# A change to a kernel

A Trainium2 kernel in raw Bass. Each change is traced through the code before it is run; then its result is given, and at the end why.

## The inputs

From the reference program:

~~~python
D_MODEL = 2048
BATCH = 1
SEQ = 512
DEPTH = 2
PLE_DIM = 256
N_HEADS = 16
Q_LORA = 512
KV_LORA = 512
QK_NOPE = 128
QK_ROPE = 64
QK_HEAD = QK_NOPE + QK_ROPE
V_HEAD = 128
ATT_WIDTH = N_HEADS * V_HEAD
ROPE_THETA = 10000.0
Q_BLOCK = 128
CONV_WIDTH = D_MODEL
CONV_K = 3
CONV_GROUPS = 16
N_MIXERS = 2
N_MLA = (DEPTH + 1) // 2
N_CONV = DEPTH // 2
EPS = 1e-6
kernel_name = "hybrid_mla_shortconv_ple"
_drawn_inputs = setup_inputs
def setup_inputs(seed: int = 0) -> dict:
    key = jax.random.key(seed)
    ks = jax.random.split(key, 24)
    nrm = lambda k, shape, fan: jax.random.normal(k, shape, jnp.float32) * (fan ** -0.5)
    gain = lambda k, shape: 1.0 + 0.05 * jax.random.normal(k, shape, jnp.float32)
    x = jax.random.normal(ks[0], (BATCH, SEQ, D_MODEL), jnp.float32)
    p = jax.random.normal(ks[1], (DEPTH, BATCH, SEQ, PLE_DIM), jnp.float32)
    offset = jax.random.randint(ks[2], (BATCH, 1), 0, 1024, dtype=jnp.int32)
    positions = offset + jnp.arange(SEQ, dtype=jnp.int32)[None, :]
    norm_g = gain(ks[3], (DEPTH, D_MODEL))
    a_w_in = nrm(ks[4], (N_MLA, D_MODEL, Q_LORA + KV_LORA + QK_ROPE + ATT_WIDTH), D_MODEL)
    a_q_norm_g = gain(ks[5], (N_MLA, Q_LORA))
    a_kv_norm_g = gain(ks[6], (N_MLA, KV_LORA))
    a_w_q_up = nrm(ks[7], (N_MLA, Q_LORA, N_HEADS * QK_HEAD), Q_LORA)
    a_w_kv_up = nrm(ks[8], (N_MLA, KV_LORA, N_HEADS * (QK_NOPE + V_HEAD)), KV_LORA)
    a_qn_g = gain(ks[9], (N_MLA, QK_HEAD))
    a_kn_g = gain(ks[10], (N_MLA, QK_HEAD))
    a_w_out = nrm(ks[11], (N_MLA, ATT_WIDTH, D_MODEL), ATT_WIDTH)
    b_w_in = nrm(ks[12], (N_CONV, D_MODEL, 4 * CONV_WIDTH), D_MODEL)
    b_conv_w = nrm(ks[13], (N_CONV, CONV_K, CONV_WIDTH), CONV_K)
    b_w_out = nrm(ks[14], (N_CONV, CONV_WIDTH, D_MODEL), CONV_WIDTH)
    ple_w_proj = nrm(ks[15], (DEPTH, PLE_DIM, D_MODEL), PLE_DIM)
    ple_norm_g = gain(ks[16], (DEPTH, D_MODEL))
    ple_w_gate = nrm(ks[17], (DEPTH, D_MODEL, D_MODEL), D_MODEL)
    ple_b_gate = 0.02 * jax.random.normal(ks[18], (DEPTH, D_MODEL), jnp.float32)
    return {"x": x, "p": p, "positions": positions, "norm_g": norm_g,
            "a_w_in": a_w_in, "a_q_norm_g": a_q_norm_g, "a_kv_norm_g": a_kv_norm_g,
            "a_w_q_up": a_w_q_up, "a_w_kv_up": a_w_kv_up, "a_qn_g": a_qn_g, "a_kn_g": a_kn_g,
            "a_w_out": a_w_out, "b_w_in": b_w_in, "b_conv_w": b_conv_w, "b_w_out": b_w_out,
            "ple_w_proj": ple_w_proj, "ple_norm_g": ple_norm_g, "ple_w_gate": ple_w_gate,
            "ple_b_gate": ple_b_gate}
def setup_inputs(seed=0):
    import zlib
    import numpy as np
    out = dict(_drawn_inputs(seed))
    spreads = {}
    factors = {'a_q_norm_g': 8.0,
     'a_kv_norm_g': 8.0,
     'a_qn_g': 8.0,
     'a_kn_g': 8.0,
     'ple_b_gate': 64.0,
     'ple_norm_g': 5.997}
    for name, (base, spread) in spreads.items():
        noise = np.random.default_rng([zlib.crc32(name.encode()), seed]).standard_normal(out[name].shape)
        drawn = base * np.exp(spread * noise) if base else spread * noise
        out[name] = __import__('jax').numpy.asarray(drawn.astype(out[name].dtype))
    for name, factor in factors.items():
        out[name] = (out[name] * factor).astype(out[name].dtype)
    return out
~~~

## The kernel

This version passes the check below. Parts that the changes do not touch are left out, as marked.

~~~python
from contextlib import ExitStack
import numpy as np
import concourse.bass as bass
import concourse.mybir as mybir
F32 = mybir.dt.float32
F32R = mybir.dt.float32r
I32 = mybir.dt.int32
ALU = mybir.AluOpType
ACT = mybir.ActivationFunctionType
AX = mybir.AxisListType
P = 128
D = 2048
T = 512
KT = D // P
TT = T // P
PLE = 256
PLE_KT = PLE // P
HEADS = 16
PAIRS = HEADS // 2
LORA = 512
LT = LORA // P
NOPE, ROPE, VH = 128, 64, 128
# ... lines 23 to 28 left out
RING = 8
# ... lines 30 to 38 left out
FIRST_SLOT = {}
# ... lines 40 to 53 left out
S_AT = {3: 0, 2: 512, 0: 896, 1: 1024}
PT_AT = {0: 0, 1: 512, 3: 896, 2: 1024}
J_GROUPS = ((3,), (2, 0), (1,))
J_ORDER = tuple(j for group in J_GROUPS for j in group)
PACKED = P * TT * (TT + 1) // 2
PT_PARTS = ((0, 512), (512, 1024), (1024, PACKED))
def build(nc, A, out):
    ctx = ExitStack()
    with ctx:
# ... lines 63 to 80 left out
        U = overlay("region_u", [("U_hi", [P, KT, T], F32R), ("U_lo", [P, KT, T], F32R)],
                    [("e0_raw", [P, KT, T], F32)])
        V = overlay("region_v", [("V_hi", [P, KT, T], F32R), ("V_lo", [P, KT, T], F32R)],
# ... lines 84 to 89 left out
        S = overlay("region_s",
# ... lines 91 to 97 left out
        gates = sb("gates", [P, 2, T])
        rnorm = sb("rnorm", [P, 3, T])
        cols = sb("cols", [P, NCOLS])
        ident = sb("ident", [P, P])
# ... lines 102 to 123 left out
        U_hi, U_lo, V_hi, V_lo = U["U_hi"], U["U_lo"], V["V_hi"], V["V_lo"]
        tile_a, tile_b, tile_c, tile_d = S["tile_a"], S["tile_b"], S["tile_c"], S["tile_d"]
        squares, total = S["squares"], S["total"]
        q_raw, kv_raw = S["q_raw"], V["kv_raw"]
        heads4 = q_raw[:].rearrange("p t (h f) -> p t h f", h=2)
        keys4 = kv_raw[:, :, 0:2 * NOPE].rearrange("p t (h f) -> p t h f", h=2)
# ... lines 130 to 136 stand in the diff
        weights_hi = sem("weights_hi")
        weights_split = sem("weights_split")
        weights_used = sem("weights_used")
# ... lines 140 to 152 left out
        st_aout = Stage("aout", KT, None)
        st_ple0 = Stage("ple0", KT, st_aout)
        st_conv = Stage("conv", 4 * KT, st_ple0)
        st_bout = Stage("bout", KT, st_conv)
        st_ple1 = Stage("ple1", KT, st_bout)
# ... lines 158 to 162 left out
        proj_done, proj_copied, proj_raw = sem("proj_done"), sem("proj_copied"), sem("proj_raw")
        ss_added, var_k_ready, rstd_k_ready = sem("ss_added"), sem("var_k_ready"), sem("rstd_k_ready")
        var_q_ready, scale_q_ready = sem("var_q_ready"), sem("scale_q_ready")
        k_scaled, rope_terms, q_roped = sem("k_scaled"), sem("rope_terms"), sem("q_roped")
        heads_turned, heads_hi, heads_split = sem("heads_turned"), sem("heads_hi"), sem("heads_split")
# ... lines 168 to 171 left out
        pv_done, y_ready, y_hi_done, y_split = sem("pv_done"), sem("y_ready"), sem("y_hi_done"), sem("y_split")
# ... lines 173 to 185 left out
        out_a, out_b = Out("aout"), Out("bout")
        ple_a, ple_b = Ple("ple0"), Ple("ple1")
# ... lines 188 to 191 left out
        SQ_X, SQ_C, SQ_E0 = 0, KT, KT + 2 * LT
        SQ_H2, SQ_E1 = SQ_E0 + KT, SQ_E0 + 2 * KT
# ... lines 194 to 197 left out
        def col(name, n=0, width=1):
            at = COLS[name]
            if isinstance(n, int):
                return cols[:, at + n:at + n + width]
            return cols[:, bass.ds(n + at, width)]
        def f32(ap):
            return ap.bitcast(F32)
# ... lines 205 to 235 left out
        def _(sp):
            for name, slots, width in STAGES:
                src, s0 = A["w_" + name], FIRST_SLOT[name]
# ... lines 239 to 294 left out
        def _(pe):
# ... lines 296 to 300 left out
            def dense_tile(st, n, adv, t, mov_hi, mov_lo, moving_ready=None):
# ... lines 302 to 306 left out
                for q in range(SPT):
                    s0 = st.slot + SPT * t + q
                    pe.wait_ge(weights_split, adv + (s0 + 1))
                    for b in range(KPS):
# ... lines 311 to 314 left out
                        mm = split_mm(banks[:, t, :], (w_hi[:, s0 % RING, w], w_lo[:, s0 % RING, w],
# ... lines 316 to 325 left out
            def sum_features(stat, sq_to, row, bank):
# ... lines 327 to 329 left out
                pe.matmul(banks[:, bank, :], ones[:], total[:, row, :], start=True, stop=True).then_inc(stat_done, 1)
# ... lines 331 to 333 left out
            for q in range(RING):
                s0 = FIRST_SLOT["kr"] + q
                pe.wait_ge(weights_split, s0 + 1)
                for b in range(KT // RING):
                    k = q * (KT // RING) + b
                    w = slice(b * ROPE, (b + 1) * ROPE)
                    mm = split_mm(banks[0:ROPE, KR_BANK, :], (w_hi[:, s0 % RING, w], w_lo[:, s0 % RING, w],
                                                              U_hi[:, k, :], U_lo[:, k, :]), k == 0, k == KT - 1)
                mm.then_inc(weights_used, 1)
            def turn_kr():
                pe.wait_ge(kr_scaled, 1)
                for t in range(TT):
                    mm = pe.transpose(banks[:, KR_TURN_BANK, t * ROPE:(t + 1) * ROPE],
                                      tile_a[0:ROPE, 0, t * P:(t + 1) * P], ident[0:ROPE, 0:ROPE])
                mm.then_inc(kr_turned, 1)
                sum_features(STAT_KV, SQ_C + LT, 0, STAT_BANK)
                sum_features(STAT_Q, SQ_C + 2 * LT, 1, STAT_BANK + 1)
            dense(st_gate, U_hi, U_lo, None, {0: turn_kr})
            c_hi, c_lo = V["c_hi"], V["c_lo"]
            kT_hi, kT_lo, qT_hi, qT_lo = V["kT_hi"], V["kT_lo"], V["qT_hi"], V["qT_lo"]
            v_hi, v_lo, probs, pT_hi, pT_lo = S["v_hi"], S["v_lo"], S["probs"], S["pT_hi"], S["pT_lo"]
            def project(p, t, part):
                if part == 1:
                    pe.wait_ge(proj_raw, p * 8 + (t + 1))
                width, c0 = (512, 0) if part == 0 else (QW, LT)
                for k in range(LT):
                    s0 = FIRST_SLOT["qkv"] + 4 * part + k
                    if t == 0:
                        pe.wait_ge(weights_split, p * RING + (s0 + 1))
                    tok = slice(t * P, (t + 1) * P)
                    mm = split_mm(banks[:, t, 0:width],
                                  (c_hi[:, c0 + k, tok], c_lo[:, c0 + k, tok],
                                   w_hi[:, s0 % RING, 0:width], w_lo[:, s0 % RING, 0:width]), k == 0, k == LT - 1)
                    if t == TT - 1:
# ... lines 368 to 397 stand in the diff
                    n = (j + 1) * P
                    dst = scores[:, S_AT[j]:S_AT[j] + n]
                    q, r = slice(j * P, (j + 1) * P), slice(h * ROPE, (h + 1) * ROPE)
                    pe.matmul(dst, qT_hi[:, h, q], kT_hi[:, h, 0:n], start=True, stop=False)
# ... lines 402 to 407 stand in the diff
                        mm.then_inc(scores_done, 1)
            def turn_probs(p, h):
                pe.wait_ge(probs_ready, p * 8 + 4 * (h + 1))
                for group in ((0,), (1, 3), (2,)):
                    for k in group:
                        for j in range(k, TT):
                            at = PT_AT[k] + (j - k) * P
                            mm = pe.transpose(scores[:, at:at + P], probs[:, S_AT[j] + k * P:S_AT[j] + (k + 1) * P],
                                              ident[:])
                    mm.then_inc(probs_turned, 1)
            def weigh_values(p, first, h, parts=((1, 0), (2, 1), (2, 3), (3, 2))):
# ... lines 419 to 422 left out
                for part, k in parts:
                    pe.wait_ge(pT_split, p * 6 + (3 * h + part))
                    src = slice(PT_AT[k], PT_AT[k] + (TT - k) * P)
                    mm = split_mm(banks[:, O_BANK, k * P:], (v_hi[:, k, h * VH:(h + 1) * VH], v_lo[:, k, h * VH:(h + 1) * VH],
                                                             pT_hi[:, src], pT_lo[:, src]), k == 0, k == 2)
                    if k == 2:
                        mm.then_inc(pv_done, 1)
            def attend(p, first, last):
                score(p, first, 0)
                if not last:
# ... lines 433 to 435 left out
                if not last:
                    project(p + 1, 3, 0)
                weigh_values(p, first, 0)
                score(p, first, 1)
                if not last:
                    for t in range(3):
# ... lines 442 to 457 stand in the diff
                pe.wait_ge(st_gate.taken, KT - TT + t + 1)
# ... lines 459 to 470 stand in the diff
            def embed(ple, stage, sq0):
                pe.wait_ge(ple.p_split, PLE_KT)
                for n in range(KT):
                    s0 = FIRST_SLOT[stage] + n // 2
                    if n % 2 == 0:
                        pe.wait_ge(weights_split, s0 + 1)
                    if n >= 4:
                        pe.wait_ge(squared, sq0 + n - 3)
                    for k in range(PLE_KT):
                        at = (n % 2) * PLE_KT * P + k * P
                        mm = split_mm(banks[:, 4 + n % 4, :], (w_hi[:, s0 % RING, at:at + P], w_lo[:, s0 % RING, at:at + P],
                                                               S["p_hi"][:, k, :], S["p_lo"][:, k, :]),
                                      k == 0, k == PLE_KT - 1)
                    mm.then_inc(weights_used if n % 2 else ple.e_done, 1)
            pe.wait_ge(y_ready, HEADS)
            embed(ple_a, "e0", SQ_E0)
            dense(st_ple0, V_hi, V_lo, out_a.h_split, {0: lambda: sum_features(STAT_E0, SQ_E0 + KT, 0, STAT_BANK)})
            dense(st_conv, U_hi, U_lo, ple_a.u_split,
                  {0: lambda: sum_features(STAT_H2, SQ_H2 + KT, 1, STAT_BANK)})
            dense(st_bout, V_hi, V_lo, yc_split)
# ... lines 491 to 493 left out
        def _(act):
            def root(stat, bank):
                act.wait_ge(stat_done, stat + 1)
                act.activation(rnorm[:, STAT_AT[stat], :], banks[:, bank, :], ACT.Sqrt,
                               bias=eps_col[:, 0:1], scale=1.0 / STAT_OF[stat]).then_inc(root_done, 1)
# ... lines 499 to 540 left out
            def gate_turn(i, first, last):
                for t in range(4):
# ... lines 543 to 546 left out
                    act.dma_start(gate_dram[i * 4 + t], gates[:, t % 2, :]).then_inc(gate_saved[t % 2], 16)
# ... lines 548 to 550 left out
            kT_hi, qT_hi = V["kT_hi"], V["qT_hi"]
            v_hi, probs, pT_hi = S["v_hi"], S["probs"], S["pT_hi"]
            def load_gate(head, side):
                act.dma_start(gates[:, side, :], gate_dram[head]).then_inc(gate_loaded[side], 16)
            def take(p, first, t, part):
                bank = banks[:, t, :]
                if t < TT - 1:
                    act.wait_ge(proj_done, p * 2 * (TT - 1) + ((TT - 1) * part + t + 1))
                else:
                    act.wait_ge(weights_used, p * RING + (FIRST_SLOT["qkv"] + 4 * (part + 1)))
                if part == 0:
                    if t == 0 and not first:
                        act.wait_ge(v_split, p)
                    act.activation(kv_raw[:, t, :], bank, ACT.Copy).then_inc(proj_copied, 1)
                    act.wait_ge(proj_copied, p * 8 + (t + 1))
                    for h in range(2):
                        mm = act.activation(bank[:, h * NOPE:(h + 1) * NOPE], bank[:, h * NOPE:(h + 1) * NOPE],
                                            ACT.Square, accum_out=ss_k[:, t, h:h + 1])
                else:
                    act.activation(q_raw[:, t, :], bank[:, 0:QW], ACT.Copy).then_inc(proj_copied, 1)
                    act.wait_ge(proj_copied, p * 8 + (TT + t + 1))
                    for h in range(2):
# ... lines 573 to 584 stand in the diff
            def exponent(p, h):
                for n, j in enumerate(J_ORDER):
                    s = slice(S_AT[j], S_AT[j] + (j + 1) * P)
                    act.wait_ge(shift_ready, p * 8 + (4 * h + n + 1))
                    act.activation(probs[:, s], scores[:, s], ACT.Exp, bias=shift[:, j:j + 1],
                                   scale=scale_q[:, j, h:h + 1], accum_out=row_sum[:, j:j + 1]).then_inc(exp_done, 1)
            def probs_round(p, h, parts=(0, 1, 2)):
                for n in parts:
                    a, b = PT_PARTS[n]
                    act.wait_ge(probs_turned, p * 6 + (3 * h + n + 1))
                    act.activation(pT_hi[:, a:b], scores[:, a:b], ACT.Copy).then_inc(pT_hi_done, 1)
            def y_round(p, h):
                act.wait_ge(y_ready, p * 2 + (h + 1))
                act.activation(U_hi[:, p * 2 + h, :], gates[:, h, :], ACT.Copy).then_inc(y_hi_done, 1)
            def attend(p, first, last):
                nxt = FIRST_SLOT["qkv"] + RING + 4
                exponent(p, 0)
                if not first:
                    act.wait_ge(y_split, p * 2)
                    load_gate(p * 2 + 1, 1)
                if not last:
                    for t in range(3):
                        take(p + 1, False, t, 0)
                probs_round(p, 0)
                split_slots(slot_hi, nxt, p * RING, 2)
                if not last:
# ... lines 611 to 613 left out
                if not last:
                    split_slots(slot_hi, nxt + 4, p * RING, 4)
                exponent(p, 1)
                if not last:
                    act.wait_ge(y_split, p * 2 + 1)
# ... lines 619 to 634 stand in the diff
            for side in range(2):
                act.wait_ge(gate_saved[side], 16 * KT // 2)
            for side in range(2):
                load_gate(side, side)
            for t in range(TT):
                take(0, True, t, 0)
            split_slots(slot_hi, FIRST_SLOT["qkv"] + RING, 0, 4)
# ... lines 642 to 653 stand in the diff
                act.dma_start(tile_a[:, half, :], src[n]).then_inc(o.res_loaded[half], 16)
            def output(st, o, src, dst_hi):
                load_res(o, src, 0, 0)
                load_res(o, src, 1, 1)
                def turn(i, first, last):
                    for t in range(4):
                        split_slots(slot_hi, st.slot + RING + SPT * t, i * 16, SPT)
                        act.wait_ge(st.taken, i * 4 + (t + 1))
                        act.activation(dst_hi[:, i * 4 + t, :], tile_b[:, t % 2, :], ACT.Copy).then_inc(o.h_hi, 1)
                        if not (last and t >= 2):
                            load_res(o, src, i * 4 + (t + 2), t % 2)
                loop(act, KT // 4, turn)
            def embed(ple, layer, stage, e_raw, sq0):
                act.dma_start(gates[:], A["p"][layer].rearrange("k p n -> p k n")).then_inc(ple.p_loaded, 16)
                act.wait_ge(ple.p_loaded, 16)
                for k in range(PLE_KT):
                    act.activation(S["p_hi"][:, k, :], gates[:, k, :], ACT.Copy).then_inc(ple.p_hi, 1)
                for n in range(KT):
                    if n % 2:
                        act.wait_ge(weights_used, FIRST_SLOT[stage] + n // 2 + 1)
                    else:
                        act.wait_ge(ple.e_done, n // 2 + 1)
                    act.wait_ge(summed, sq0 + n - 1)
                    act.activation(e_raw[:, n, :], banks[:, 4 + n % 4, :], ACT.Copy)
                    act.activation(squares[:, n % 2, :], banks[:, 4 + n % 4, :], ACT.Square).then_inc(squared, 1)
                    if n % 2:
                        slot_hi(FIRST_SLOT[stage] + RING + n // 2)
            def gated(st, ple, stat, layer, dst_dram, sq0):
                root_at = stat
                def turn(i, first, last):
                    for t in range(4):
                        split_slots(slot_hi, st.slot + RING + SPT * t, i * 16, SPT)
                        if first and t == 0:
                            root(root_at, STAT_BANK)
                        tile_done(act, st, i, t)
                        if not (first and t < 2):
                            act.wait_ge(ple.h_ready, i * 4 + (t - 1))
                        act.activation(tile_a[:, t % 2, :], banks[:, t, :], ACT.Sigmoid,
                                       bias=col(f"pleb{layer}", i * 4 + t)).then_inc(st.taken, 1)
                        act.wait_ge(ple.h_ready, i * 4 + (t + 1))
                        act.dma_start(dst_dram[i * 4 + t], tile_d[:, t % 2, :]).then_inc(ple.stored[t % 2], 16)
                        if layer == 0:
                            act.activation(U_hi[:, i * 4 + t, :], tile_d[:, t % 2, :], ACT.Copy,
                                           scale=col("norm1", i * 4 + t)).then_inc(ple.u_hi, 1)
                            act.wait_ge(summed, i * 4 + (sq0 + t - 1))
                            act.activation(squares[:, t % 2, :], tile_d[:, t % 2, :], ACT.Square).then_inc(squared, 1)
                loop(act, KT // 4, turn)
            output(st_aout, out_a, A["x"], V_hi)
            embed(ple_a, 0, "e0", U["e0_raw"], SQ_E0)
            gated(st_ple0, ple_a, STAT_E0, 0, h2_dram, SQ_H2)
            def conv_turn(i, first, last):
                for t in range(4):
                    split_slots(slot_hi, st_conv.slot + RING + SPT * t, i * 16, SPT)
                    if first and t == 0:
                        root(STAT_H2, STAT_BANK)
                    if t == 2:
                        act.wait_ge(st_conv.taken, i * 4 + 3)
                        act.activation(tile_b[:, 0, :], tile_b[:, 0, :], ACT.Silu).then_inc(silu_done, 1)
                act.wait_ge(conv_ready, i + 1)
                act.activation(V_hi[:, i, :], tile_c[:, 0, :], ACT.Copy).then_inc(yc_hi, 1)
            loop(act, KT, conv_turn)
            for half in range(2):
                act.wait_ge(ple_a.stored[half], 16 * KT // 2)
            output(st_bout, out_b, h2_dram, U_hi)
            embed(ple_b, 1, "e1", V["e1_raw"], SQ_E1)
            gated(st_ple1, ple_b, STAT_E1, 1, out, None)
            for half in range(2):
                act.wait_ge(ple_b.stored[half], 16 * KT // 2)
        @block.vector
        def _(dve):
            def add_square(at, row, first, parity):
                dve.wait_ge(squared, at + 1)
                if first:
                    dve.tensor_copy(total[:, row, :], squares[:, parity, :]).then_inc(summed, 1)
                else:
                    dve.wait_ge(summed, at)
                    dve.tensor_tensor(total[:, row, :], total[:, row, :], squares[:, parity, :], ALU.add).then_inc(
# ... lines 731 to 738 left out
            x_raw = V["x_raw"]
            dve.wait_ge(cols_loaded, 32)
            for c in range(KT // 4):
                slot_lo(c)
                dve.wait_ge(x_loaded[c], 16)
                for k in range(4 * c, 4 * c + 4):
                    dve.wait_ge(u_hi, k + 1)
                    dve.scalar_tensor_tensor(U_lo[:, k, :], x_raw[:, k, :], col("norm0", k), f32(U_hi[:, k, :]),
                                             ALU.mult, ALU.subtract).then_inc(u_split, 1)
# ... lines 748 to 775 left out
            def angles():
                two_pi = 2 * np.pi
                parts, rest = [], two_pi
                for bits in (5, 13, 21):
                    part = float(np.floor(rest * 2.0 ** bits) / 2.0 ** bits)
# ... lines 781 to 791 left out
                for s in range(2):
# ... lines 793 to 796 left out
                    src = ang
                    for part in parts:
                        step(dve.scalar_tensor_tensor(r, turns, -part, src, ALU.mult, ALU.add))
                        src = r
# ... lines 801 to 853 left out
            kT_hi, kT_lo, qT_hi, qT_lo = V["kT_hi"], V["kT_lo"], V["qT_hi"], V["qT_lo"]
            swapped, k_rope = S["swapped"], S["k_rope"]
            q_tail = heads4[:, :, :, NOPE:]
            def k_variance(p):
                dve.wait_ge(proj_raw, p * 8 + 4)
# ... lines 859 to 861 left out
                dve.tensor_scalar(var_k[:], ss_sum[:], 1.0 / QKH, EPS, ALU.mult, ALU.add).then_inc(var_k_ready, 1)
            def scale_keys(p):
                dve.wait_ge(rstd_k_ready, p + 1)
                r = rstd_k[:].unsqueeze(3)
                dve.tensor_tensor(keys4, keys4, r.to_broadcast([P, TT, 2, NOPE]), ALU.mult)
                dve.tensor_tensor(k_rope[:], kr_rot[:].unsqueeze(2).to_broadcast([P, TT, 2, ROPE]),
                                  r.to_broadcast([P, TT, 2, ROPE]), ALU.mult).then_inc(k_scaled, 1)
            def rotate_queries(p, part):
                tok, at = (slice(0, TT - 1) if part == 0 else slice(TT - 1, TT)), p * 4 + 2 * part
                n = tok.stop - tok.start
                tail, swap = q_tail[:, tok], swapped[:, tok]
                dve.wait_ge(proj_copied, p * 8 + (TT + tok.stop))
                for a, b in ((slice(0, HALF), slice(HALF, ROPE)), (slice(HALF, ROPE), slice(0, HALF))):
                    ins = dve.tensor_tensor(swap[:, :, :, a], tail[:, :, :, b],
                                            tables[:, 0, 1, tok, a].unsqueeze(2).to_broadcast([P, n, 2, HALF]), ALU.mult)
                ins.then_inc(rope_terms, 1)
                dve.wait_ge(rope_terms, at + 1)
                dve.tensor_tensor(tail, tail, tables[:, 0, 0, tok, :].unsqueeze(2).to_broadcast([P, n, 2, ROPE]),
                                  ALU.mult).then_inc(rope_terms, 1)
                dve.wait_ge(rope_terms, at + 2)
                dve.tensor_tensor(swap, swap, tail, ALU.add).then_inc(q_roped, 1)
# ... lines 883 to 894 stand in the diff
                for n, group in enumerate(J_GROUPS):
                    dve.wait_ge(scores_done, p * 6 + (3 * h + n + 1))
# ... lines 897 to 900 left out
                    for j in group:
                        dve.scalar_tensor_tensor(shift[:, j:j + 1], peak[:, j:j + 1], -1.0, scale_q[:, j, h:h + 1],
                                                 ALU.mult, ALU.mult).then_inc(shift_ready, 1)
            def normalise(p, h):
                for n, j in enumerate(J_ORDER):
# ... lines 906 to 910 left out
                    dve.tensor_scalar(probs[:, s], probs[:, s], row_inv[:, j:j + 1], None, ALU.mult).then_inc(
                        probs_ready, 1)
            def probs_rest(p, h, parts=(0, 1, 2)):
                for n in parts:
                    a, b = PT_PARTS[n]
                    dve.wait_ge(pT_hi_done, p * 6 + (3 * h + n + 1))
                    dve.tensor_tensor(pT_lo[:, a:b], scores[:, a:b], f32(pT_hi[:, a:b]), ALU.subtract).then_inc(
                        pT_split, 1)
            def gate_head(p, h):
                dve.wait_ge(pv_done, p * 2 + (h + 1))
                dve.wait_ge(gate_loaded[h], p * 16 + 16)
                dve.tensor_tensor(gates[:, h, :], banks[:, O_BANK, :], gates[:, h, :], ALU.mult).then_inc(y_ready, 1)
            def attend(p, first, last):
# ... lines 924 to 926 left out
                probs_rest(p, 0)
                split_slots(slot_lo, nxt, p * RING, 2)
                if not last:
# ... lines 930 to 932 left out
                if not last:
                    scale_keys(p + 1)
                    slot_lo(nxt + 4, p * RING)
                peaks(p, 1)
# ... lines 937 to 953 stand in the diff
            k_variance(0)
# ... lines 955 to 967 stand in the diff
                    for t in range(4):
                        n = i * 4 + t
                        split_slots(slot_lo, st.slot + RING + SPT * t, i * 16, SPT)
                        tile_done(dve, st, i, t)
                        dve.wait_ge(o.res_loaded[t % 2], i * 32 + 16 * (t // 2 + 1))
                        dve.tensor_tensor(tile_b[:, t % 2, :], banks[:, t, :], tile_a[:, t % 2, :], ALU.add).then_inc(
                            st.taken, 1)
                        dve.wait_ge(o.h_hi, n + 1)
                        dve.tensor_tensor(dst_lo[:, n, :], tile_b[:, t % 2, :], f32(dst_hi[:, n, :]),
                                          ALU.subtract).then_inc(o.h_split, 1)
                loop(dve, KT // 4, turn)
            def embed(ple, stage, sq0):
                for k in range(PLE_KT):
                    dve.wait_ge(ple.p_hi, k + 1)
                    dve.tensor_tensor(S["p_lo"][:, k, :], gates[:, k, :], f32(S["p_hi"][:, k, :]),
                                      ALU.subtract).then_inc(ple.p_split, 1)
                for n in range(KT):
                    add_square(sq0 + n, 0, n == 0, n % 2)
                    if n % 2:
                        slot_lo(FIRST_SLOT[stage] + RING + n // 2)
            def gated(st, ple, stat, layer, h_hi, h_lo, e_raw, sq0):
                def turn(i, first, last):
                    for t in range(4):
                        n = i * 4 + t
                        half = t % 2
                        split_slots(slot_lo, st.slot + RING + SPT * t, i * 16, SPT)
                        if first and t == 0:
                            invert(stat)
                        dve.scalar_tensor_tensor(tile_b[:, half, :], e_raw[:, n, :], col(f"pleg{layer}", n), R(stat),
                                                 ALU.mult, ALU.mult).then_inc(ple.e_normed, 1)
                        dve.tensor_tensor(tile_c[:, half, :], f32(h_hi[:, n, :]), f32(h_lo[:, n, :]), ALU.add).then_inc(
                            ple.h_joined, 1)
                        dve.wait_ge(st.taken, n + 1)
                        dve.wait_ge(ple.e_normed, n + 1)
                        dve.tensor_tensor(tile_b[:, half, :], tile_a[:, half, :], tile_b[:, half, :], ALU.mult).then_inc(
                            ple.gated, 1)
                        dve.wait_ge(ple.gated, n + 1)
                        dve.wait_ge(ple.h_joined, n + 1)
                        if not (first and t < 2):
                            dve.wait_ge(ple.stored[half], i * 32 + 16 * (t // 2))
                            if layer == 0:
                                dve.wait_ge(squared, i * 4 + (sq0 + t - 1))
                        dve.tensor_tensor(tile_d[:, half, :], tile_b[:, half, :], tile_c[:, half, :], ALU.add).then_inc(
                            ple.h_ready, 1)
                        if layer == 0:
                            dve.wait_ge(ple.u_hi, n + 1)
                            dve.scalar_tensor_tensor(U_lo[:, n, :], tile_d[:, half, :], col("norm1", n),
                                                     f32(U_hi[:, n, :]), ALU.mult, ALU.subtract).then_inc(ple.u_split, 1)
                            add_square(i * 4 + (sq0 + t), 1, first and t == 0, half)
                loop(dve, KT // 4, turn)
            output(st_aout, out_a, V_hi, V_lo)
            embed(ple_a, "e0", SQ_E0)
            gated(st_ple0, ple_a, STAT_E0, 0, V_hi, V_lo, U["e0_raw"], SQ_H2)
            conv_in = S["conv_in"]
            dve.memset(conv_in[:, 0:TAPS - 1], 0.0).then_inc(pad_zero, 1)
            taps = [tile_a[:, 0, :], tile_a[:, 1, :], tile_c[:, 1, :]]
            def conv_turn(i, first, last):
                r, r2 = R(STAT_H2), rnorm[:, R_SQUARE, :]
                for t in range(4):
                    split_slots(slot_lo, st_conv.slot + RING + SPT * t, i * 16, SPT)
                    if first and t == 0:
                        invert(STAT_H2)
                        dve.tensor_tensor(r2, r, r, ALU.mult).then_inc(rnorm_sq, 1)
# ... lines 1031 to 1033 left out
                    ps = banks[:, t, :]
                    if t == 0:
                        dve.tensor_tensor(tile_a[:, 0, :], ps, r2, ALU.mult).then_inc(st_conv.taken, 1)
                    elif t == 1:
                        dve.wait_ge(st_conv.taken, i * 4 + 1)
                        dve.tensor_tensor(conv_in[:, TAPS - 1:], ps, tile_a[:, 0, :], ALU.mult).then_inc(
                            st_conv.taken, 1)
                        dve.wait_ge(st_conv.taken, i * 4 + 2)
                        dve.tensor_scalar(taps[1], conv_in[:, 2:], col("conv", i * TAPS + 2), None,
                                          ALU.mult).then_inc(tap_done, 1)
                        dve.wait_ge(tap_done, i * 3 + 1)
                        dve.scalar_tensor_tensor(taps[2], conv_in[:, 1:T + 1], col("conv", i * TAPS + 1), taps[1],
                                                 ALU.mult, ALU.add).then_inc(tap_done, 1)
                        dve.wait_ge(tap_done, i * 3 + 2)
                        dve.scalar_tensor_tensor(taps[1], conv_in[:, 0:T], col("conv", i * TAPS), taps[2],
                                                 ALU.mult, ALU.add).then_inc(tap_done, 1)
                    elif t == 2:
                        dve.tensor_tensor(tile_b[:, 0, :], ps, r, ALU.mult).then_inc(st_conv.taken, 1)
                    else:
                        dve.tensor_tensor(tile_b[:, 1, :], ps, r, ALU.mult).then_inc(st_conv.taken, 1)
                        dve.wait_ge(silu_done, i + 1)
                        dve.wait_ge(tap_done, i * 3 + 3)
                        dve.tensor_tensor(taps[2], tile_b[:, 0, :], taps[1], ALU.mult).then_inc(conv_part, 1)
                        dve.wait_ge(conv_part, i + 1)
                        dve.wait_ge(st_conv.taken, i * 4 + 4)
                        dve.tensor_tensor(tile_c[:, 0, :], tile_b[:, 1, :], taps[2], ALU.mult).then_inc(conv_ready, 1)
                dve.wait_ge(yc_hi, i + 1)
                dve.tensor_tensor(V_lo[:, i, :], tile_c[:, 0, :], f32(V_hi[:, i, :]), ALU.subtract).then_inc(yc_split, 1)
            loop(dve, KT, conv_turn)
            output(st_bout, out_b, U_hi, U_lo)
            embed(ple_b, "e1", SQ_E1)
            gated(st_ple1, ple_b, STAT_E1, 1, U_hi, U_lo, V["e1_raw"], None)
def _tiles(w):
    k, n = w.shape
    return np.ascontiguousarray(
        w.reshape(k // SLOT, KPS, P, n // P, P).transpose(3, 0, 2, 1, 4).reshape(-1, P, SLOT))
# ... lines 1070 to 1105 left out
def kernel(**inputs):
# ... lines 1107 to 1110 left out
    A = {k: nc.dram_tensor("in_" + k, v.shape, mybir.dt.from_np(v.dtype), kind="ExternalInput").ap() for k, v in arrays.items()}
# ... lines 1112 to 1115 left out
~~~

## The check

Each version is built for the chip and then run in the instruction-level simulator with its race detector on. The run must end, and the outputs must be finite and agree with the reference within bounds. A version can fail by a data race, a semaphore race, a deadlock, NaN or inf, wrong values, a read of memory that it has not written, or a refusal by the build. The simulator fills memory that was never written with NaN and refuses most reads of bytes that still belong to an earlier tile. The race detector takes semaphore waits and drains, with what follows from them, as order. Queue order serves between TensorE's matmuls and transposes, except in the row-tile case below; on another engine it does not order a compute instruction's write after an earlier compute instruction's read, whatever the distance. It also counts as data races, when nothing orders them, two engines on one PSUM bank and 32-partition quadrant, reads included; two matmuls from different row tiles of one tiling mode into one bank and quadrant; and two Pool instructions in which different Q7 cores both read or both write the same 16 partitions, the cores being counted from each operand's start partition. A wait on an engine's compute instruction covers its earlier compute instructions. Most reads of SBUF or PSUM bytes last written under another tensor's name are refused, padding included.

## Change 1, to the kernel above

~~~diff
--- before.py
+++ after.py
@@ -130,7 +130,9 @@
         banks = ctx.enter_context(nc.psum_tensor("banks", [P, 8, 512], F32))
         scores = banks[:, 4:7, :].rearrange("p b n -> p (b n)")
         STAT_BANK, KR_BANK, KR_TURN_BANK, O_BANK = 4, 6, 7, 7
-        TURN_BANK = (0, 1, 2, 0, 1, 3)
+        TURN_BANK = (0, 1, 2, 0, 3, 1)
+        TURN_ROW = (0, 1, 2, 0, 2, 1)
+        TURN_GAIN = ("kn", "kn", None, "qn", None, "qn")
         gate_dram = nc.dram_tensor("gate_spill", [KT, P, T], F32, kind="Internal").ap()
         h2_dram = nc.dram_tensor("h2_spill", [KT, P, T], F32, kind="Internal").ap()
         raw_loaded = [sem(f"raw_loaded{i}") for i in range(RAW)]
@@ -368,30 +370,32 @@
                         mm.then_inc(weights_used, 1)
                 if t < TT - 1:
                     mm.then_inc(proj_done, 1)
-            def turn_heads(p, part, g):
-                if part == 0:
-                    if g == 0:
-                        pe.wait_ge(k_scaled, p + 1)
-                    pe.wait_ge(proj_raw, p * 8 + (g + 5))
-                elif g < 2:
-                    if g == 0:
-                        pe.wait_ge(proj_copied, p * 8 + 8)
-                    pe.wait_ge(heads_split, p * 6 + (g + 1))
-                else:
+            def turn_keys(p, g):
+                if g == 0:
+                    pe.wait_ge(k_scaled, p + 1)
+                pe.wait_ge(proj_raw, p * 8 + (g + 5))
+                for t in range(TT):
+                    src = keys4[:, t, g, :] if g < 2 else S["k_rope"][:, t, :, :].rearrange("p h f -> p (h f)")
+                    mm = pe.transpose(banks[:, TURN_BANK[g], t * P:(t + 1) * P], src, ident[:])
+                mm.then_inc(heads_turned, 1)
+            def turn_queries(p, g):
+                if g == 0:
+                    pe.wait_ge(proj_copied, p * 8 + 8)
+                    pe.wait_ge(heads_split, p * 6 + 1)
+                elif g == 1:
                     pe.wait_ge(q_roped, p * 2 + 2)
                     pe.wait_ge(proj_raw, p * 8 + 8)
+                else:
+                    pe.wait_ge(heads_split, p * 6 + 2)
                 for t in range(TT):
-                    if g < 2:
-                        src = keys4[:, t, g, :] if part == 0 else heads4[:, t, g, 0:NOPE]
-                    elif part == 0:
-                        src = S["k_rope"][:, t, :, :].rearrange("p h f -> p (h f)")
+                    if g == 1:
+                        src = S["swapped"][:, t, :, :].rearrange("p h f -> p (h f)")
                     else:
-                        src = S["swapped"][:, t, :, :].rearrange("p h f -> p (h f)")
-                    mm = pe.transpose(banks[:, TURN_BANK[3 * part + g], t * P:(t + 1) * P], src, ident[:])
+                        src = heads4[:, t, g // 2, 0:NOPE]
+                    mm = pe.transpose(banks[:, TURN_BANK[3 + g], t * P:(t + 1) * P], src, ident[:])
                 mm.then_inc(heads_turned, 1)
             def score(p, first, h):
-                if h == 0:
-                    pe.wait_ge(heads_split, p * 6 + 6)
+                pe.wait_ge(heads_split, p * 6 + (4 + 2 * h))
                 if not (first and h == 0):
                     pe.wait_ge(pT_split, p * 6 + 3 * h)
                 for j in J_ORDER:
@@ -402,6 +406,8 @@
                     pe.matmul(dst[:, j * P:n], ident_r[:], mask_r[:], start=False, stop=False)
                     pe.matmul(dst, qT_hi[:, h, q], kT_lo[:, h, 0:n], start=False, stop=False)
                     pe.matmul(dst, qT_lo[:, h, q], kT_hi[:, h, 0:n], start=False, stop=False)
+                    if h == 0 and j == J_ORDER[0]:
+                        pe.wait_ge(heads_split, p * 6 + 5)
                     mm = split_mm(dst, (qT_hi[r, 2, q], qT_lo[r, 2, q], kT_hi[r, 2, 0:n], kT_lo[r, 2, 0:n]),
                                   False, True)
                     if j != 2:
@@ -442,16 +448,14 @@
                         project(p + 1, t, 1)
                 turn_probs(p, 1)
                 if not last:
-                    turn_heads(p + 1, 0, 0)
-                    turn_heads(p + 1, 0, 1)
+                    turn_keys(p + 1, 0)
+                    turn_keys(p + 1, 1)
                     project(p + 1, 3, 1)
-                    turn_heads(p + 1, 0, 2)
-                if not last:
-                    turn_heads(p + 1, 1, 0)
-                    turn_heads(p + 1, 1, 1)
+                    turn_keys(p + 1, 2)
                 weigh_values(p, first, 1, ((1, 0),))
                 if not last:
-                    turn_heads(p + 1, 1, 2)
+                    for g in range(3):
+                        turn_queries(p + 1, g)
                 weigh_values(p, first, 1, ((2, 1), (2, 3), (3, 2)))
             pe.wait_ge(c_split, 2 * LT)
             for t in range(TT):
@@ -459,12 +463,12 @@
                 project(0, t, 0)
             for t in range(3):
                 project(0, t, 1)
-            turn_heads(0, 0, 0)
-            turn_heads(0, 0, 1)
+            turn_keys(0, 0)
+            turn_keys(0, 1)
             project(0, 3, 1)
-            turn_heads(0, 0, 2)
+            turn_keys(0, 2)
             for g in range(3):
-                turn_heads(0, 1, g)
+                turn_queries(0, g)
             loop(pe, PAIRS, attend)
             pe.wait_ge(heads_split, 6 * PAIRS)
             dense(st_aout, U_hi, U_lo, y_split)
@@ -573,12 +577,11 @@
                         mm = act.activation(bank[:, h * QKH:(h + 1) * QKH], bank[:, h * QKH:(h + 1) * QKH],
                                             ACT.Square, accum_out=ss_q[:, t, h:h + 1])
                 mm.then_inc(proj_raw, 1)
-            def heads_round(p, part, g):
-                dst, name = (kT_hi, "kn") if part == 0 else (qT_hi, "qn")
-                x = 3 * part + g
+            def heads_round(p, x):
+                dst, row, gain = (kT_hi if x < 3 else qT_hi), TURN_ROW[x], TURN_GAIN[x]
                 act.wait_ge(heads_turned, p * 6 + (x + 1))
-                act.activation(dst[:, g, :], banks[:, TURN_BANK[x], :], ACT.Copy,
-                               scale=col(name) if g < 2 else 1.0).then_inc(heads_hi, 1)
+                act.activation(dst[:, row, :], banks[:, TURN_BANK[x], :], ACT.Copy,
+                               scale=col(gain) if gain else 1.0).then_inc(heads_hi, 1)
             def v_round(p):
                 act.wait_ge(proj_raw, p * 8 + 4)
                 act.activation(v_hi[:], kv_raw[:, :, 2 * NOPE:], ACT.Copy).then_inc(v_hi_done, 1)
@@ -619,16 +622,16 @@
                     load_gate(p * 2 + 2, 0)
                     for t in range(3):
                         take(p + 1, False, t, 1)
-                    heads_round(p + 1, 0, 0)
-                    heads_round(p + 1, 0, 1)
-                probs_round(p, 1, (0,))
+                    heads_round(p + 1, 0)
+                    heads_round(p + 1, 1)
+                probs_round(p, 1, (0, 1))
                 if not last:
                     take(p + 1, False, 3, 1)
-                    heads_round(p + 1, 0, 2)
-                probs_round(p, 1, (1, 2))
-                if not last:
-                    for g in range(3):
-                        heads_round(p + 1, 1, g)
+                    heads_round(p + 1, 2)
+                probs_round(p, 1, (2,))
+                if not last:
+                    for x in range(3, 6):
+                        heads_round(p + 1, x)
                     act.wait_ge(pv_done, p * 2 + 2)
                     v_round(p + 1)
                 y_round(p, 1)
@@ -642,12 +645,11 @@
             act.wait_ge(kr_ready, 1)
             for t in range(3):
                 take(0, True, t, 1)
-            heads_round(0, 0, 0)
-            heads_round(0, 0, 1)
+            heads_round(0, 0)
+            heads_round(0, 1)
             take(0, True, 3, 1)
-            heads_round(0, 0, 2)
-            for g in range(3):
-                heads_round(0, 1, g)
+            for x in range(2, 6):
+                heads_round(0, x)
             v_round(0)
             loop(act, PAIRS, attend)
             def load_res(o, src, n, half):
@@ -883,12 +885,12 @@
             def query_variance(p):
                 dve.wait_ge(proj_raw, p * 8 + 8)
                 dve.tensor_scalar(var_q[:], ss_q[:], QKH * EPS, None, ALU.add).then_inc(var_q_ready, 1)
-            def heads_rest(p, part, g):
-                lo, hi, name = (kT_lo, kT_hi, "kn") if part == 0 else (qT_lo, qT_hi, "qn")
-                x = 3 * part + g
+            def heads_rest(p, x):
+                hi, lo = (kT_hi, kT_lo) if x < 3 else (qT_hi, qT_lo)
+                row, gain = TURN_ROW[x], TURN_GAIN[x]
                 dve.wait_ge(heads_hi, p * 6 + (x + 1))
-                dve.scalar_tensor_tensor(lo[:, g, :], banks[:, TURN_BANK[x], :], col(name) if g < 2 else 1.0,
-                                         f32(hi[:, g, :]), ALU.mult, ALU.subtract).then_inc(heads_split, 1)
+                dve.scalar_tensor_tensor(lo[:, row, :], banks[:, TURN_BANK[x], :], col(gain) if gain else 1.0,
+                                         f32(hi[:, row, :]), ALU.mult, ALU.subtract).then_inc(heads_split, 1)
             def peaks(p, h):
                 if h == 0:
                     dve.wait_ge(scale_q_ready, p + 1)
@@ -937,17 +939,17 @@
                 normalise(p, 1)
                 if not last:
                     rotate_queries(p + 1, 0)
-                    heads_rest(p + 1, 0, 0)
-                    heads_rest(p + 1, 0, 1)
+                    heads_rest(p + 1, 0)
+                    heads_rest(p + 1, 1)
+                probs_rest(p, 1, (0,))
+                if not last:
                     rotate_queries(p + 1, 1)
-                probs_rest(p, 1, (0,))
-                if not last:
-                    heads_rest(p + 1, 0, 2)
+                    heads_rest(p + 1, 2)
                     query_variance(p + 1)
                 probs_rest(p, 1, (1, 2))
                 if not last:
-                    for g in range(3):
-                        heads_rest(p + 1, 1, g)
+                    for x in range(3, 6):
+                        heads_rest(p + 1, x)
                     split_slots(slot_lo, nxt + 5, p * RING, 3)
                 gate_head(p, 1)
             dve.wait_ge(kr_ready, 1)
@@ -955,13 +957,13 @@
             scale_keys(0)
             split_slots(slot_lo, FIRST_SLOT["qkv"] + RING, 0, 4)
             rotate_queries(0, 0)
-            heads_rest(0, 0, 0)
-            heads_rest(0, 0, 1)
+            heads_rest(0, 0)
+            heads_rest(0, 1)
             rotate_queries(0, 1)
-            heads_rest(0, 0, 2)
+            heads_rest(0, 2)
             query_variance(0)
-            for g in range(3):
-                heads_rest(0, 1, g)
+            for x in range(3, 6):
+                heads_rest(0, x)
             loop(dve, PAIRS, attend)
             def output(st, o, dst_hi, dst_lo):
                 def turn(i, first, last):
~~~

### Trace

1. Hunks in the diff's order.
 - Tables: `TURN_BANK` becomes (0,1,2,0,3,1). `TURN_ROW` and `TURN_GAIN` are new.
 - PE turns: `turn_heads` splits into `turn_keys` and `turn_queries`, touching banks 0, 1, 2, 3 and `heads_turned`, `heads_split`, `k_scaled`, `q_roped`, `proj_raw`, `proj_copied`.
 - `score`: the wait on `heads_split` goes from p*6+6 at h==0 to p*6+4 at h==0 and p*6+6 at h==1. A wait for p*6+5 is added before the first rope product.
 - PE `attend`: all three query turns move behind `weigh_values(..., ((1, 0),))`.
 - PE prologue: renamed calls.
 - ACT: `heads_round(p, x)`. `probs_round(p, 1, (0, 1))` now comes before `take(p + 1, False, 3, 1)`, and part 2 comes after heads 2.
 - DVE: `heads_rest(p, x)`. `probs_rest(p, 1, (0,))` moves ahead of `rotate_queries(p + 1, 1)`.

2. Do the tables agree? x=0,1,2 give k0 in bank 0 row 0, k1 in bank 1 row 1, and k_rope in bank 2 row 2. x=3 is q0 in bank 0 row 0 with gain "qn". x=4 is q rope in bank 3 row 2 with no gain. x=5 is q1 in bank 1 row 1 with "qn". On PE, g=0 uses `heads4[:, t, 0]`, g=1 uses `swapped`, and g=2 uses `g // 2` = 1. Banks are TURN_BANK[3+g] = 0, 3, 1. Values and rows match.

3. Are the query turns guarded?
 - g=0 writes bank 0 after `heads_split` >= p*6+1, which is x=0 read by DVE. DVE itself waited on `heads_hi`, so ACT's read is covered too.
 - g=1 writes bank 3 after `proj_raw` >= p*8+8, the end of ACT's reads in take 3, and its source is ready at `q_roped` >= p*2+2.
 - g=2 writes bank 1 after `heads_split` >= p*6+2.
 All three are closed by those lines.

4. Do the operands in `score` exist at the earlier waits? For h=0, the first four products use `qT[:, 0]` and `kT[:, 0]`. These are x=3 and x=0, both in by count 4. The rope product uses `qT[.., 2, ..]` (x=4) and `kT[.., 2, ..]` (x=2), both in by count 5, and `pe.wait_ge(heads_split, p * 6 + 5)` stands before it at j=3. Later j values follow on the same PE queue. For h=1 count 6 covers x=5. The data reads hold.

5. The old count-6 wait at h==0 also did a second job: it freed bank 1 and bank 3 for the next projection. What frees them now? Bank 3 was last read for x=4, covered by count 5. Bank 0 was last read for x=3, covered by count 4. Bank 1 is now last read for x=5, by `heads_round(p, 5)` on ACT and `heads_rest(p, 5)` on DVE. Only count 6 reports that.

6. Which PE write into bank 1 comes next? After `score(p, first, 0)` the hidden lines 433 to 435 sit under `if not last:`. ACT's `attend` does `take(p + 1, False, t, 0)` for t in 0..2 before `probs_round(p, 0)`, so PE must run `project(p + 1, t, 0)` for t=0..2 there, and then `turn_probs(p, 0)`. That is three lines: the for, the call and the turn. `score(p, first, 1)`, which holds the count-6 wait, is printed afterwards. `project` for part 0 has no `proj_raw` wait. At t==0 it waits on `weights_split`, and at t=1 it waits on nothing and writes `banks[:, 1, 0:512]`.

7. Does the weight wait close it? Middle trip, p=1: `project(2, 0, 0)` waits for `weights_split` of slots FIRST+16+k, k=0..3. DVE made these in `attend(0)`: `slot_lo(nxt + 4, p * RING)` gives FIRST+16. `split_slots(slot_lo, nxt + 5, p * RING, 3)` gives FIRST+17..19, printed after `for x in range(3, 6): heads_rest(p + 1, x)`. A wait on the k=1 slot therefore covers `heads_rest(1, 5)`, and through its `heads_hi` wait also ACT's read. Bank 1 is written later than that. Trips 1 to 6 are ordered, if by a side path. The last trip projects nothing.

8. First trip, p=0: `project(1, 0, 0)` waits for slots FIRST+8..FIRST+11. DVE made these in the prologue by `split_slots(slot_lo, FIRST_SLOT["qkv"] + RING, 0, 4)`, which is printed before `rotate_queries(0, 0)` and before every `heads_rest(0, x)`. ACT likewise runs `split_slots(slot_hi, FIRST_SLOT["qkv"] + RING, 0, 4)` ahead of its `heads_round` calls. So the weight wait says nothing about x=5.

9. Any other order in trip 0? `score(0, True, 0)` waits for counts 4 and 5 only. The `pT_split` wait is skipped by `if not (first and h == 0)`. The printed score lines hold no other wait, and lines 419 to 422 belong to `weigh_values`, which runs later. `turn_probs(0, 0)` waits on `probs_ready`, which would cover x=5 by DVE order, but it stands after the three projections, because ACT takes them before it rounds turned probabilities. Hence the start=True matmul of `project(1, 1, 0)` into bank 1, all quadrants, is unordered with ACT's `activation(dst[:, 1, :], banks[:, 1, :])` and DVE's `scalar_tensor_tensor` for x=5. The Trainium skill's PSUM page says two engines on one bank and quadrant collide and must be guarded by semaphore, reads included. This is both a same-byte write-after-read and a bank conflict.

10. Could timing hide it? PE has the remaining score products and bank 0's products in between, so the values may well come out right. Between PE's write and these ACT and DVE reads the detector counts only semaphore waits and drains, with what follows from them, so distance does not help.

11. Remaining places: deadlock. ACT's `probs_round(p, 1, (0, 1))` needs only `probs_turned`, made before `turn_keys`. ACT's take 3 needs `project(p+1, 3, 1)`, issued before `turn_keys(p+1, 2)`. DVE's `probs_rest(p, 1, (0,))` needs only ACT's part 0. `weigh_values` (1,0) needs that, then the query turns need `q_roped`, from `rotate_queries(p+1, 1)` after take 3. No cycle appears.

12. Does `heads_round(p+1, x)` overwrite kT or qT under `score(p, first, 1)`? `heads_turned` increments come from turns issued after those matmuls on PE, and matmuls complete in order. Safe. The reordered `probs_round` part 1 writes pT_hi after `probs_turned`, which follows `weigh_values(p, first, 0)` on PE. Also safe. Operand kinds and shapes are unchanged, so no build refusal is in view.

13. Weighing: one fault stands, in trip 0 between PE's bank-1 projection for pair 1 and the ACT/DVE reads for x=5. The missing order is the count-6 wait that moved to h==1. The only uncertainty is hidden lines 433 to 435, whose three lines are accounted for. The forecast is that the race detector stops this version with a data race on PSUM bank 1.

Verdict before the run: it fails with a data race (chance of passing: 8 in 100).

### Result

The version failed with a data race.

~~~text
PsumBankConflict: PSUM bank conflict (core 0): PE WRITE(banks) and the earlier DVE READ(banks) both use PSUM bank 1, partitions 0-31, and nothing orders them: the earlier instruction is DVE instruction #281 and engine PE is only synchronized with DVE instructions through #280.
Prior Instruction I-10046 : DVE TensorScalarPtr wait:S[heads_hi]>=6 out=[dt.float32r@qT_lo_set+512:[[1536, 128], [1, 512]]] in=[dt.float32@banks_set+512:[[4096, 128], [1, 512]], dt.float32@cols_set+40:[[314, 128], [1, 1]], dt.float32@qT_hi_set+512:[[1536, 128], [1, 512]]] op0=AluOpType.mult reverse0=False op1=AluOpType.subtract reverse1=False apply_transpose=False is_tensor_scalar_addr=False is_scalar_tensor_tensor=True is_tensor_tensor_scan=False negate_second_output=False  update:S[heads_split]++1
Current Instruction I-2371 :  PE Matmult out=[dt.float32@banks_set+512:[[4096, 128], [1, 512]]] in=[dt.float32r@w_hi_set:[[4096, 128], [1, 512]], dt.float32r@c_hi_set+128:[[4096, 128], [1, 128]]] start_tensor_calc=True stop_tensor_calc=False tile_size=(128, 128) tile_position=(0, 0) 
~~~

## Trying a fix

Step 9 found this: DVE #281 (I-10046, `heads_hi`>=6) is the x=5 bank-1 read of `heads_rest`, and I-2371 is `project(1, 1, 0)`. PE is synchronized only through DVE #280. Count 6 must return before the projections; after `score(p, first, 0)` the early scores still start at count 4.

~~~diff
--- before.py
+++ after.py
@@ -436,4 +436,5 @@
             def attend(p, first, last):
                 score(p, first, 0)
+                pe.wait_ge(heads_split, p * 6 + 6)
                 if not last:
                     for t in range(3):
~~~

Count 6 covers DVE's x=5 read and, through `heads_hi`, ACT's read, before any projection of the next pair. Banks 0, 2 and 3 are covered by the same wait. All three query turns of pair p precede `attend(p)` on PE, so the wait needs nothing issued later and adds no deadlock. The count-6 wait in `score` at h==1 becomes redundant. The remaining risk is an order in left-out lines that the early stop hid. Chance of passing: 88 in 100.

The patched version passed the check.

The pass bears out the missing count-6 order under the check; the patched version was not run on a chip. The patch cures the race and keeps the count-4 and count-5 starts in `score`. "Count 6 must return before the projections" is too strong: `project(p + 1, 0, 0)` writes bank 0, which count 4 frees. Its possible overlap with the x=5 reads is given up. A count-6 wait in `project` ahead of the t=1 write would keep it.

## Why change 1 failed

Before the change, PE's `pe.wait_ge(heads_split, p * 6 + 6)` at h == 0 stood ahead of every score matmul, and so ahead of the next pair's projections. It ordered both engines' reads of the turned queries before the bank-1 write. The second head's queries in bank 1 were x=4 then and are x=5 now.

The deciding rule is in the Trainium skill's PSUM page: two engines on one bank and quadrant need semaphore order. That page makes a collision a hardware error with mostly wrong reads, but only on overlap. A bank-1 write that landed before the reads would also give them the wrong data, with no collision. PE has many matmuls between the count-5 wait and this write, so actual harm on a chip is unclear.

The trace in hindsight. Steps 5, 6, 8 and 9 decided it: the move of count 6, the projection that follows, the weight wait in trip 0, and the missing order at t=1.

Step 1 is false: "all three query turns move behind" the first `weigh_values`. Two move; the rope turn already stood behind it.

Step 4 is false in a detail: of "the first four products" only three use `qT[:, 0]` and `kT[:, 0]`. The other is the mask product of `ident_r` and `mask_r`. Its conclusion about the counts is not changed.

Step 5 is false: "Only count 6 reports that." Later DVE increments report it too, as step 7 shows for `weights_split` in trips 1 to 6.

Step 6 is false in details. The left-out lines cannot all sit under `if not last:`, since `turn_probs(p, 0)` must run in the last trip too. ACT's order does not force PE to project before `turn_probs(p, 0)` either, so "must" there and "because" in step 9 are too strong. The order was inferred from left-out lines 433 to 435; the message's matmul supports it. ACT's matching race, in step 9, is not named by the message. The patched version's pass settles steps 11 and 12 under the check.

To carry over. When a change lowers or postpones a semaphore wait because its operands are ready earlier, also list the PSUM banks and other buffers that the old count freed. Check the first loop trip separately, since side waits on prefetched weights may predate the reads there.
